# A change to a kernel

A Trainium2 kernel in raw Bass. Each change is traced through the code before it is run; then its result is given, and at the end why.

## The inputs

From the reference program:

~~~python
D_MODEL = 1024
BATCH = 1
SEQ = 256
DEPTH = 1
DEC_BATCH = 8
DEC_SEQ = 1
PAST_LEN = 256
PAGE_SIZE = 128
H_A = 4
DK_A = 128
DV_A = 128
W_A = H_A * DV_A
HGRN_CHUNK = 64
H_B = 4
DK_B = 64
DV_B = 2 * DK_B
QK_B = H_B * 2 * DK_B
W_B = H_B * DV_B
Q_BLOCK = 128
NEG_INF = -1e30
N_EXPERTS = 32
TOP_K = 4
D_FF = D_MODEL
SWIGLU_LIMIT = 7.0
SWIGLU_ALPHA = 1.702
MOE_BLOCK = 128
EPS = 1e-6
IN_SPLITS = (W_A, 2 * W_A, 3 * W_A, 4 * W_A, 4 * W_A + QK_B, 4 * W_A + 2 * QK_B,
             4 * W_A + 2 * QK_B + W_B, 4 * W_A + 2 * QK_B + W_B + D_MODEL)
D_IN = 4 * W_A + 2 * QK_B + W_B + 2 * D_MODEL
kernel_name = 'hgrn2_diffattn_moe_decoder_step'
~~~

The reference program's inputs, by name, type and shape:

~~~text
x_prompt: float32 [1, 256, 1024]
x_sample: float32 [8, 1, 1024]
cache_k: float32 [1, 20, 128, 4, 128]
cache_v: float32 [1, 20, 128, 4, 128]
state_hgrn: float32 [1, 8, 4, 128, 128]
page_table: int32 [8, 2]
c_prompt: float32 [1, 1024]
c_sample: float32 [8, 1024]
w_mod: float32 [1, 1024, 6144]
b_mod: float32 [1, 6144]
g_pre_mix: float32 [1, 1024]
g_post_mix: float32 [1, 1024]
g_pre_ffn: float32 [1, 1024]
g_post_ffn: float32 [1, 1024]
w_in: float32 [1, 1024, 5632]
hgrn_lb: float32 [2, 512]
g_hgrn: float32 [1, 4, 128]
lam_q1: float32 [1, 64]
lam_k1: float32 [1, 64]
lam_q2: float32 [1, 64]
lam_k2: float32 [1, 64]
g_subln: float32 [1, 128]
w_proj_a: float32 [1, 512, 1024]
w_proj_b: float32 [1, 512, 1024]
w_out: float32 [1, 1024, 1024]
w_router: float32 [1, 1024, 32]
b_router: float32 [1, 32]
w_gate_up: float32 [1, 32, 1024, 2048]
b_gate_up: float32 [1, 32, 2048]
w_down: float32 [1, 32, 1024, 1024]
b_down: float32 [1, 32, 1024]
~~~

## The kernel

This version passes the check below. Parts that the changes do not touch are left out, as marked.

~~~python
import math
from contextlib import ExitStack
import numpy as np
import concourse.bass as bass
from concourse import mybir
F32 = mybir.dt.float32
BF16 = mybir.dt.bfloat16
I32 = mybir.dt.int32
U32 = mybir.dt.uint32
ALU = mybir.AluOpType
ACT = mybir.ActivationFunctionType
AX = mybir.AxisListType.X
P = 128
D = 1024
KC = D // P
TP = 256
NS = 8
T = TP + NS
NCH = 3
# ... lines 20 to 22 left out
CHUNK = 64
NHC = TP // CHUNK
# ... lines 25 to 27 left out
E = 32
TOPK = 4
M = 32
MAXB = E + T * TOPK // M + 1
# ... lines 32 to 43 left out
CONST_WIDTHS = [("ident", 128), ("ones", 128), ("tri", 128), ("iota_slot", M), ("iota_e", E), ("onehot_e", E),
                ("steps", 9), ("slot", 1), ("causal", 128), ("bias", H * 384), ("scan", T),
                ("sbias", PAST + 1), ("pair", 32), ("selt", NS), ("maps", 2), ("lamc", 2)]
CONST = {}
_at = 0
for _n, _w in CONST_WIDTHS:
    CONST[_n] = (_at, _w)
    _at += _w
NCONST = _at
def constants():
    c = np.zeros((P, NCONST), np.float32)
    def put(name, a):
        at, w = CONST[name]
        c[: a.shape[0], at:at + w] = a
    p = np.arange(P)
    put("ident", np.eye(P))
# ... lines 60 to 71 left out
    put("scan", np.tile((np.arange(T) % CHUNK != 0) & (np.arange(T) < TP), (P, 1)))
# ... lines 73 to 80 left out
    put("onehot_e", (p[:, None] % E == np.arange(E)[None, :]).astype(np.float32))
# ... lines 82 to 106 left out
AUX = {n: i for i, n in enumerate(AUX_ORDER)}
# ... lines 108 to 110 left out
def build(nc, a, o):
    ctx = ExitStack()
    with ctx:
# ... lines 114 to 116 left out
        def S(name):
            if name not in sems:
                sems[name] = ctx.enter_context(nc.semaphore(name))
            return sems[name]
# ... lines 121 to 124 left out
        at = 12 * SLOT
# ... lines 126 to 140 left out
        cst = sb("cst", [P, NCONST])
# ... lines 142 to 164 left out
        PB = [ctx.enter_context(nc.psum_tensor(f"PB{i}", [P, 512], F32)) for i in range(8)]
        def C(name, rows=P):
            at, w = CONST[name]
            return cst[0:rows, at:at + w]
        ident = C("ident")
        def late_tile(i, n=H * T):
            return late[:, i * H * T:i * H * T + n]
        AQ, FG, LN, GC, KK, KD, ET, OA, OB = (
# ... lines 173 to 178 left out
        at = base + 4096 + H * T
# ... lines 180 to 210 left out
        bias_t = gates[0:E, 3 * D:4 * D]
        wr = sb("wr", [P, KC, E])
        wrA = C("scan")[:, 0:KC * E].rearrange("p (k e) -> p k e", k=KC)
        br = sb("br", [P, E])
        VC, VG1, VG2, VLB, VGA, VGB, NV = 0, 72, 80, 88, 96, 100, 101
        at += H * T
        assert at + 612 <= 8 * SLOT
        ssm = late[:, at:at + 612]
        sS = ssm[:, 0:128].rearrange("p (g r) -> p g r", g=NPG)
        sP = ssm[0:64, 128:128 + PAST + 1]
        sC = ssm[0:64, 388:420]
        sD = ssm[:, 420:516]
        self_prod = ssm[:, 516:548].rearrange("p (b h) -> p b h", b=NS)
        self_lhs = ssm[:, 548:612]
        self_lhs4 = self_lhs.rearrange("p (b h m) -> p b h m", b=NS, h=H)
        sPb = att_even[0:64, 0, 0:P]
        sm = {}
        at = 0
        for n, w in (("ssq", 3), ("rs", 3), ("lb", 12), ("omlb", 4), ("lam", 8), ("egl", 16), ("nm", 16),
                     ("l", 16), ("r", 16), ("snm", 1), ("sl", 1), ("sr", 1), ("top", 24), ("idx", 24),
                     ("idf", 24), ("ge", 12), ("gs", 3), ("gr", 3), ("g", 12), ("grel", 12),
                     ("nb", 32), ("incl", 32), ("cmp", 32), ("first", NCH), ("y2", 6), ("vaT", 32), ("vbT", 32),
                     ("osa", 32), ("osb", 32), ("gsl", 1), ("coef", 1), ("s2", 6), ("rs2", 3), ("lcon", 2 * E)):
            sm[n] = (at, w)
            at += w
        assert at <= 672, at
        def sv(n, lo=0, hi=None, rows=P, r0=0):
            s, w = sm[n]
            return small[r0:rows, s + lo:s + (w if hi is None else hi)]
        mo = {}
        modf = mod[:, :, :].rearrange("p g n -> p (g n)")
        attf = att_even[:, :, :].rearrange("p m n -> p (m n)")
        dead, _w = CONST["bias"]
# ... lines 244 to 249 stand in the diff
        b_down = [modf[:, 0:512], gpost[:, :]]
        gate_T = wr[:, :, :].rearrange("p k e -> p (k e)")[:, 0:NCH * E]
        mo["xT"] = cst[:, dead:dead + 256]
        mo["actT"] = cst[:, dead + 256:dead + 512]
        onehot = cst[:, dead + 512:dead + 896].rearrange("p (c k e) -> p c k e", c=NCH, k=TOPK)
        mask = cst[:, dead + 896:dead + 992].rearrange("p (c e) -> p c e", c=NCH)
        lg = cst[:, dead + 992:dead + 1088].rearrange("p (c e) -> p c e", c=NCH)
        picked = cst[:, dead + 1088:dead + 1472].rearrange("p (c k e) -> p c k e", c=NCH, k=TOPK)
        place = mo["Pm"].rearrange("p (c e) -> p c e", c=NCH)
        ytile = cst[:, dead:dead + D]
        mo["eqG"] = cst[:, dead + 1088:dead + 1472]
        mo["Pg"] = cst[:, dead + 512:dead + 608]
        square = modf[:, 0:D]
        ysq = modf[:, 0:512]
        ffn_scale = [(0, D, gates[:, 0:D])]
        ffn_shift = [(0, 512, tok[:, :]), (512, D, gpost[:, :])]
        ffn_scale_s = [(0, 768, attf[0:NS, :]), (768, D, C("sbias", NS)[:, 0:256])]
        ffn_shift_s = [(0, 512, modf[0:NS, 1024:1536]), (512, D, gpre[0:NS, :])]
        x1r = big[:, 3 * UNIT:3 * UNIT + NCH * D].rearrange("p (c d) -> p c d", c=NCH)
        g2r = big[:, 4 * UNIT:4 * UNIT + 2 * D].rearrange("p (s d) -> p s d", s=2)
        outr = big[:, 5 * UNIT:5 * UNIT + NCH * D].rearrange("p (c d) -> p c d", c=NCH)
        acc_of = {(0, 0): PB[0], (0, 1): PB[1], (1, 0): PB[2], (1, 1): PB[3]}
        GU = PB[4]
        DN, MISC, ACC2 = (PB[5 + ((AUX["pos"] + 1) + i) % 3] for i in range(3))
        def acc(c, half):
            return acc_of[c, half][:, :]
        def unit_slot(n):
            if n % NSLOT == NSLOT - 1:
                return hTG[:, 0:UNIT]
            return big[:, (n % NSLOT) * UNIT:(n % NSLOT + 1) * UNIT]
        def unit_landed(n):
            return S(f"w{n % NSLOT}_landed"), 16 * (n // NSLOT + 1)
        def slot(i):
# ... lines 283 to 300 left out
        def _(sp):
# ... lines 302 to 310 left out
            for dst, src in ((vrows[VC:VC + 8, :], a["c_prompt"].rearrange("a (k p) -> (a k) p", p=P)),
                             (vrows[VC + 8:VC + 72, :], a["c_sample"].rearrange("a (k p) -> (a k) p", p=P)),
                             (ident, a["consts"][:, 0:P])):
# ... lines 314 to 372 left out
            for j in range(4):
                cols = slice(j * 256, (j + 1) * 256)
# ... lines 375 to 382 left out
        def _(pool):
# ... lines 384 to 469 left out
            pool.tensor_copy(sel[:, :], C("onehot_e", 96)).then_inc(S("sel_ready"), 1)
# ... lines 471 to 475 left out
            for j in range(4):
                for half in range(2):
                    pool.dma_start(b_down[half][32 * j:32 * j + 32, :], a["b_down"][0, :, half * 512:(half + 1) * 512]
# ... lines 479 to 483 left out
        def _(pe):
# ... lines 485 to 494 left out
            def tr(out, in_, n=P):
                return pe.transpose(out, in_, ident[0:n, 0:n])
# ... lines 497 to 510 left out
            def mods_after(u, half):
                for _ in range(MODS_AFTER[2 * IN_ORDER.index(u) + half]):
# ... lines 513 to 539 left out
            def in_tok(u, *between):
                names = IN_NAMES[u]
                banks = [proj_bank(n) for n in names]
                for half in range(2):
                    w = unit("in", u, half)
                    for c in range(2):
                        for k in range(KC):
                            mm = pe.matmul(banks[c][:, half * 256:(half + 1) * 256], hT[:, k, c * P:(c + 1) * P],
                                           w[:, k * 256:(k + 1) * 256], start=(k == 0), stop=(k == KC - 1))
                        if half:
                            mm.then_inc(S("proj_full"), 1)
                        for step in between[3 * half + c]:
                            step[0](*step[1:])
                    for k in range(KC):
                        j = k % 4
                        mm = pe.matmul(banks[2][32 * j:32 * j + 32, half * 256:(half + 1) * 256], hT[:, k, T - 32:T],
                                       w[:, k * 256:(k + 1) * 256], start=(k < 4), stop=(k >= 4))
                    mm.then_inc(S("proj_full" if half else "tok_half"), 1)
                    mods_after(u, half)
                    for step in between[3 * half + 2]:
# ... lines 560 to 610 left out
            def value_rows(name):
# ... lines 612 to 614 left out
                full(pe.matmul(bank[0:NS, :], C("selt"), tok[:, :], start=True, stop=True))
            def value_cols(name):
                bank = begin(name)
                for h in range(H):
                    mm = pe.matmul(bank[:, h * NS:(h + 1) * NS], tok[:, h * P:(h + 1) * P], C("selt"),
# ... lines 620 to 656 left out
            def sample_scores():
# ... lines 658 to 663 left out
                full(pe.matmul(bank[0:64, PAST:PAST + 1], self_lhs, C("ones")[:, 0:1], start=True, stop=True))
# ... lines 665 to 680 left out
            def sample_outputs():
                bank = begin("sv")
                pe.wait_ge(S("vals_ready"), 1)
                for h in range(H):
                    mm = pe.matmul(bank[:, h * NS:(h + 1) * NS], vals[:, h * P:(h + 1) * P],
                                   C("onehot_e")[:, h:E:H], start=True, stop=True)
                full(mm)
            def state_outputs():
                bank = begin("so")
                pe.wait_ge(S("vals_ready"), 2)
                for h in range(H):
                    mm = pe.matmul(bank[:, h * NS:(h + 1) * NS], vals[:, h * P:(h + 1) * P],
                                   C("onehot_e")[:, 0:NS], start=True, stop=True)
                full(mm)
            def head_sums(branch, sq):
                for i in range(3):
                    bank = begin(f"n{branch}{i}")
                    pe.wait_ge(S(f"sq{branch}_ready"), 1)
                    full(pe.matmul(bank[:, 0:352], C("ones"), sq[:, i * 352:(i + 1) * 352], start=True, stop=True))
# ... lines 700 to 717 left out
            in_tok(6, [(rows_from, "qs", QT, slice(TP, T), NS)],
                   [(rows_from, "tok0", KT_, slice(0, P), P)],
                   [(rows_from, "tok1", KT_, slice(P, 2 * P), P)],
                   [(rows_from, "toks", KT_, slice(TP, T), NS)],
# ... lines 722 to 730 left out
            in_T(8, [(chunk_update, 0), (value_rows, "vas"), (sample_values, 1)],
                 [(chunk_update, 1), (rows_from, "kks", KK, slice(TP, T), NS)],
# ... lines 733 to 794 left out
            out_rows(0, 0).then_inc(S("yo_full"), 1)
            pe.wait_ge(S("yt_ready"), 2)
            for i in range(2):
                full(pe.matmul(begin(f"ys{i}")[0:NS, :], C("selt"), ytile[:, i * 512:(i + 1) * 512],
                               start=True, stop=True))
            out_rows(0, 1).then_inc(S("yo_full"), 1)
            x1_T(2, 0, "xs")
            out_rows(1, 0).then_inc(S("yo_full"), 1)
            x1_T(0, 2, "xa0", "xa1")
            logits(2)
            out_rows(1, 1).then_inc(S("yo_full"), 1)
            logits(0)
            x1_T(1, 4, "xb0", "xb1")
            logits(1)
            bank = begin("pos")
            for c, blocks in ((2, (2,)), (0, (2, 0)), (1, (2, 0, 1))):
                for b in blocks:
                    pe.wait_ge(S("mask_ready"), CHUNKS.index(b) + 1)
                    mm = pe.matmul(bank[:, c * E:(c + 1) * E], C("tri") if b == c else C("ones"), mask[:, b, :],
                                   start=(b == blocks[0]), stop=(b == blocks[-1]))
            full(mm)
            for b in CHUNKS:
                mm = pe.matmul(GU[:, 0:E], C("ones"), mask[:, b, :], start=(b == 2), stop=(b == 1))
            mm.then_inc(S("totals_full"), 1)
            def zero(bank, n):
                pe.matmul(bank[:, 0:n], zeros[:, :], biases[:, 0:n], start=True, stop=False)
            def down_biases():
                pe.wait_ge(S("bdown_loaded"), 16 * 8)
                pe.wait_ge(S("gate_T_ready"), 1)
                for c in range(2):
                    for half in range(2):
                        for j in range(4):
                            rows = slice(32 * j, 32 * j + 32)
# ... lines 828 to 836 stand in the diff
                for c in range(NCH):
                    for j in range(4):
                        by_row = xn[:, c, :].rearrange("t (u g i r) -> t g u r i", u=4, g=4, r=2)[:, j]
                        mm = pe.matmul(MISC[32 * j:32 * j + 32, 0:256], mo["Pm"][:, c * M:(c + 1) * M],
                                       by_row, start=(c == 0), stop=(c == NCH - 1))
                mm.then_inc(S("gathered"), 1)
# ... lines 843 to 858 stand in the diff
                    n = rows_of[c]
                    for j in range(4):
                        mm = pe.matmul(GU[32 * j:32 * j + 32, c * P:c * P + n], mo["Pg"][0:n, c * M:(c + 1) * M],
                                       ident[0:n, 0:n], start=True, stop=True, tile_position=(0, 32 * j))
                mm.then_inc(S("gates_turned"), 1)
            pe.wait_ge(S("zeros_ready"), 1)
            pe.wait_ge(S("sel_ready"), 1)
            for c in range(2):
                for half in range(2):
                    zero(acc(c, half), 512)
            pe.wait_ge(S("P_ready"), 1)
            pe.wait_ge(S("h2_ready"), NCH + 2)
            gather()
            pe.wait_ge(S("aux_free"), AUX["rt1"] + 1)
            zero(ACC2, 256)
            pe.wait_ge(S("tab_ready"), 1)
            for e in range(E):
                if e == 2:
                    down_biases()
                first = pe.value_load(tab[0:1, e:e + 1], min_val=0, max_val=MAXB)
                last = pe.value_load(tab[0:1, e + 1:e + 2], min_val=1, max_val=MAXB)
                with pe.Fori(first, last) as b:
                    pe.wait_ge(S("xT_ready"), b + 1)
                    pe.wait_ge(S("pgT_ready"), b + 1)
                    for j in range(4):
                        pe.matmul(GU[32 * j:32 * j + 32, :], sel[:, e:e + 1].to_broadcast([96, M]), groups(biases[:, :])[:, j // 2, j % 2],
                                  start=True, stop=False)
                    for u in range(4):
                        pe.wait_ge(*unit_landed(e * NU + u))
                        w = unit_slot(e * NU + u)
                        for r in range(2):
                            for j in range(4):
                                mm = pe.matmul(GU[32 * j:32 * j + 32, :], mo["xT"][:, (2 * u + r) * M:(2 * u + r + 1) * M],
                                               groups(w[:, r * 2 * D:(r + 1) * 2 * D])[:, j // 2, j % 2],
                                               start=False, stop=(u == 3 and r == 1))
                        mm.then_inc(S("w_used"), 1)
                    pe.wait_ge(S("P_ready"), b + 2)
                    pe.wait_ge(S("y_ready"), b + 1)
                    gather()
                    scatter_prompt(False)
                    scatter_samples(False)
                    pe.wait_ge(S("pg_ready"), b + 1)
                    pe.wait_ge(S("gu_free"), b + 1)
                    pe.wait_ge(S("sig_ready"), b + 1)
                    gates_T()
                    pe.wait_ge(S("actT_ready"), b + 1)
                    for u in range(2):
                        pe.wait_ge(*unit_landed(e * NU + 4 + u))
                        w = unit_slot(e * NU + 4 + u)
                        for r in range(4):
                            for half in range(2):
                                j = 2 * half + r % 2
                                mm = pe.matmul(DN[32 * j:32 * j + 32, :], mo["actT"][:, (4 * u + r) * M:(4 * u + r + 1) * M],
                                               w[:, r * D + half * 512:r * D + (half + 1) * 512],
                                               start=(u == 0 and r < 2), stop=(u == 1 and r >= 2))
                        mm.then_inc(S("w_used"), 1)
# ... lines 915 to 923 stand in the diff
            mm.then_inc(S("samples_summed"), 1)
        @block.scalar
        def _(act):
            chain = {}
            def do(ins, sem="act_link"):
                chain[sem] = chain.get(sem, 0) + 1
                ins.then_inc(S(sem), 1)
                act.wait_ge(S(sem), chain[sem])
            for dst, src in ((vrows[VG1:VG1 + 8, :], a["g_pre_mix"].rearrange("a (k p) -> (a k) p", p=P)),
                             (vrows[VG2:VG2 + 8, :], a["g_pre_ffn"].rearrange("a (k p) -> (a k) p", p=P)),
                             (vrows[VLB:VLB + 8, :], a["hgrn_lb"].rearrange("a (k p) -> (a k) p", p=P)),
                             (vrows[VGA:VGA + 4, :], a["g_hgrn"][0]),
                             (vrows[VGB:VGB + 1, :], a["g_subln"])):
                act.dma_start(dst, src).then_inc(S("small_loaded"), 16)
            act.dma_start(x[0:NS, 2, :], a["x_sample"][:, 0, :]).then_inc(S("x_loaded"), 16)
            act.wait_ge(S("vt_ready"), 1)
            do(act.activation(VTs[:, 0:72], VT[:, 0:72], ACT.Sigmoid), "csig_ready")
            act.wait_ge(S("x_loaded"), 32)
            act.wait_ge(S("ssq_zero"), 1)
            for c in range(NCH):
                n = rows_of[c]
                do(act.activation(hTf[0:n, 0:D], x[0:n, c, :], ACT.Square,
                                  accum_out=sv("ssq", c, c + 1, n)))
            do(act.activation(sv("rs"), sv("ssq"), ACT.Sqrt, scale=1.0 / D, bias=eps[:, :]), "rms_ready")
            act.wait_ge(S("vt_ready"), 2)
            do(act.activation(sv("lb", 4, 12), sv("lb", 4, 12), ACT.Exp), "lbe_ready")
            for k in range(KC):
                act.wait_ge(S("aux_full"), AUX[f"xt{k}"] + 1)
                act.wait_ge(S("aux_free"), AUX[f"xt{k}"])
                do(act.activation(hT[:, k, :], aux(f"xt{k}")[:, 0:T], ACT.Copy))
                act.nop().then_inc(S("aux_free"), 1)
            def bank(name):
                i = PROJ[name]
                act.wait_ge(S("proj_full"), i + 1)
                return PB[i % 4]
            def take(dst, name, j, func=ACT.Copy, **kw):
# ... lines 960 to 967 left out
            def take_rows(name, dst):
                for c in range(2):
                    do(act.activation(dst[:, c, :], bank(f"{name}{c}")[:, :], ACT.Copy), "proj_free")
                if name == "va":
                    act.wait_ge(S("aux_full"), AUX["vbT"] + 1)
                do(act.activation(tok[:, :], bank(f"{name}s")[:, :], ACT.Copy), "proj_free")
            for j in range(H):
                take(QT, "bq", j, scale=0.125)
                if j == 0:
                    act.dma_start(cst[:, P:], a["consts"][:, P:]).then_inc(S("cst_loaded"), 16)
# ... lines 978 to 1017 left out
            do(act.activation(sP, sP, ACT.Exp, bias=sv("snm", rows=64), accum_out=sv("sl", rows=64)), "sp_ready")
# ... lines 1019 to 1034 left out
            for i in range(3):
# ... lines 1036 to 1038 left out
                act.nop().then_inc(S("aux_free"), 1)
# ... lines 1040 to 1050 left out
            def x1T_copy(c, i, name):
                act.wait_ge(S("aux_full"), AUX[name] + 1)
                do(act.activation(hT[:, 4 * i:4 * i + 4, c * P:(c + 1) * P],
                                  aux(name)[:, :].rearrange("p (k t) -> p k t", k=4), ACT.Copy), f"x1T{c}_copied")
                act.nop().then_inc(S("aux_free"), 1)
            act.wait_ge(S("rows_stored"), 144)
            for step, c in enumerate(CHUNKS):
                n = rows_of[c]
                y_square(c, 0)
                if c == 1:
                    act.wait_ge(S("aux_free"), AUX["xa0"])
                    for i in range(2):
                        x1T_copy(0, i, f"xa{i}")
                y_square(c, 1)
                act.wait_ge(S("squares_summed"), 2 * step + 1)
                do(act.activation(sv("rs", c, c + 1, n), sv("rs", c, c + 1, n), ACT.Sqrt, scale=1.0 / D,
                                  bias=eps[0:n, :]), "roots_ready")
                for i in range(2):
                    act.wait_ge(S("x1_half"), 2 * step + i + 1)
                    cols = slice(i * 512, (i + 1) * 512)
                    do(act.activation(square[0:n, cols], x[0:n, c, cols], ACT.Square,
                                      accum_out=sv("s2", 2 * c + i, 2 * c + i + 1, n)), "squares_ready")
                act.wait_ge(S("squares_summed"), 2 * step + 2)
                do(act.activation(sv("rs2", c, c + 1, n), sv("rs2", c, c + 1, n), ACT.Sqrt, scale=1.0 / D,
                                  bias=eps[0:n, :]), "roots_ready")
                if c == 1:
                    act.wait_ge(S("aux_free"), AUX["xb1"])
                    x1T_copy(1, 1, "xb1")
            for step, c in enumerate(CHUNKS):
                n = rows_of[c]
                act.wait_ge(S("top_ready"), step + 1)
                do(act.activation(sv("ge", 4 * c, 4 * c + 4, n), sv("top", 8 * c, 8 * c + 4, n), ACT.Exp,
                                  bias=sv("gr", c, c + 1, n), accum_out=sv("gs", c, c + 1, n)), "ge_ready")
            act.wait_ge(S("tab_ready"), 1)
            nblocks = act.value_load(tab[0:1, E:E + 1], min_val=1, max_val=MAXB)
            with act.Fori(0, nblocks) as b:
                act.wait_ge(S("w_used"), b * NU + 4)
                act.activation(mo["sig"], GU[0:64, :], ACT.Sigmoid, scale=ALPHA).then_inc(S("sig_ready"), 1)
# ... lines 1089 to 1095 stand in the diff
            act.wait_ge(S("scattered"), nblocks + 2)
            for c in range(2):
                for half in range(2):
                    do(act.activation(outr[:, c, half * 512:(half + 1) * 512], acc(c, half), ACT.Square,
                                      accum_out=sv("y2", 2 * c + half, 2 * c + half + 1)), "m2_ready")
                act.wait_ge(S("m2_summed"), c + 1)
                do(act.activation(sv("rs", c, c + 1), sv("ssq", c, c + 1), ACT.Sqrt, scale=1.0 / D,
                                  bias=eps[:, :]), "mrms_ready")
            act.wait_ge(S("samples_summed"), 1)
            do(act.activation(sv("rs", 2, 3), GU[:, 0:1], ACT.Sqrt, scale=1.0 / D, bias=eps[:, :]), "mrms_ready")
            act.wait_ge(S("first_ready"), 1)
            act.dma_start(o[0][0, 0:P, :], outr[:, 0, :]).then_inc(S("out_stored"), 16)
            act.wait_ge(S("final_ready"), 1)
            act.dma_start(o[0][0, P:TP, :], outr[:, 1, :]).then_inc(S("out_stored"), 16)
            act.wait_ge(S("final_ready"), 2)
            for j in range(2, 4):
                act.dma_start(o[1][:, 0, j * 256:(j + 1) * 256], outr[32 * j:32 * j + NS, 2, 0:256]
                              ).then_inc(S("samples_stored"), 16)
            act.wait_ge(S("out_stored"), 16 * 4)
            act.wait_ge(S("samples_stored"), 16 * 4)
            act.wait_ge(S("tok_stored"), 16 * 3)
            act.wait_ge(S("st_stored"), 16)
            for h in range(2):
                act.wait_ge(S(f"s0_{h}_stored"), 32)
        @block.vector
        def _(dve):
            chain = {}
            def do(ins, sem="dve_link"):
                chain[sem] = chain.get(sem, 0) + 1
                ins.then_inc(S(sem), 1)
                dve.wait_ge(S(sem), chain[sem])
            def bank(name):
                dve.wait_ge(S("aux_full"), AUX[name] + 1)
# ... lines 1129 to 1136 left out
            def copy(out, in_, sem="dve_link"):
                do(dve.tensor_copy(out, in_), sem)
# ... lines 1139 to 1142 left out
            copy(VT[:, 0:NV], bank("vt")[:, 0:NV])
            dve.nop().then_inc(S("aux_free"), 1)
            dve.nop().then_inc(S("vt_ready"), 1)
# ... lines 1146 to 1149 left out
            dve.nop().then_inc(S("vt_ready"), 1)
# ... lines 1151 to 1158 left out
            dve.nop().then_inc(S("xn_ready"), 1)
            def mod_rows(g):
# ... lines 1161 to 1173 left out
                dve.nop().then_inc(S("mod_free"), 1)
# ... lines 1175 to 1179 left out
            def shift_cols(SH, b4, kind):
                src = b4.rearrange("p (q j r) -> p j q r", q=4, j=4)[:, 2 * kind:2 * kind + 2, :, 0:9]
                for j in range(2):
                    copy(SH[:, 4 * j:4 * j + 4, :], src[:, j])
            def free():
                dve.nop().then_inc(S("aux_free"), 1)
# ... lines 1186 to 1204 left out
            dve.nop().then_inc(S("lam_dots"), 1)
            dve.wait_ge(S("bias_loaded"), 16)
            ts(bias_f[:, D:2 * D], bias_f[:, D:2 * D], 1.0, None, ALU.add)
            for i in range(2):
                cols = slice(i * D, (i + 1) * D)
                for part in range(3):
                    copy(biases[32 * part:32 * part + 32, cols], bias_f[:, cols])
                    if part < 2:
                        copy(bias_t, biases[32 * part:32 * part + 32, cols])
                        tt(bias_f[:, cols], bias_f[:, cols], bias_t, ALU.subtract)
            def rows_out(name, dst, ready=None):
                copy(dst, bank(name)[0:dst.shape[0], 0:dst.shape[1]])
                free()
                if ready:
                    dve.nop().then_inc(S(ready), 1)
            def query(b):
# ... lines 1221 to 1225 left out
                dve.nop().then_inc(S("k_used"), 1)
            def biased(h, m):
                i = 2 * h + m
                b = bank(f"sc{h}{m}")
                at, _w = CONST["bias"]
                s = att[h % 2]
                tt(s[:, m, :], b[:, 0:384], cst[:, at + h * 384:at + (h + 1) * 384], ALU.add)
# ... lines 1233 to 1235 left out
                dve.nop().then_inc(S("s_ready"), 1)
            def difference(h):
# ... lines 1238 to 1245 left out
                dve.nop().then_inc(S("pd_ready"), 1)
            def probs(h):
                copy(pr(h), bank(f"pt{h}")[:, 0:384])
                free()
            def out_b(h):
                copy(OB[:, h, 0:TP], bank(f"ob{h}")[:, 0:TP])
                free()
            def out_a(h):
                copy(OA[:, h, 0:TP], bank(f"oa{h}")[:, 0:TP])
# ... lines 1255 to 1286 left out
            dve.nop().then_inc(S("f_ready"), 1)
# ... lines 1288 to 1291 left out
            for h in range(H):
                do(dve.tensor_tensor_scan(GC[:, h, :], C("scan"), LN[:, h, :], 0.0, ALU.mult, ALU.add))
            dve.nop().then_inc(S("gc_ready"), 1)
            probs(1)
            for h in range(H):
                last = GC[:, h, CHUNK - 1:TP:CHUNK].unsqueeze(2).to_broadcast([P, NHC, CHUNK])
                tt(LN[:, h, 0:TP].rearrange("p (c t) -> p c t", c=NHC), last,
                   GC[:, h, 0:TP].rearrange("p (c t) -> p c t", c=NHC), ALU.subtract)
            dve.nop().then_inc(S("gd_ready"), 1)
# ... lines 1301 to 1304 left out
            dve.nop().then_inc(S("hg_qk"), 1)
# ... lines 1306 to 1309 left out
            for m in range(2):
                ts(self_lhs4[:, :, :, m], self_prod, C("maps")[:, m:m + 1], None, ALU.mult)
            dve.nop().then_inc(S("self_ready"), 1)
            out_b(1)
            tt(sP, bank("ss")[0:64, 0:PAST + 1], C("sbias", 64), ALU.add)
            free()
            do(dve.tensor_reduce(sv("snm", rows=64), sP, AX, ALU.max, negate=True))
            dve.nop().then_inc(S("ss_ready"), 1)
            dve.wait_ge(S("egl_ready"), 1)
            tt(LN[:, :, 0:TP], LN[:, :, 0:TP], KK[:, :, 0:TP], ALU.mult)
            dve.nop().then_inc(S("hg_k2"), 1)
# ... lines 1321 to 1324 left out
            do(dve.reciprocal(sv("sr", rows=64), sv("sl", rows=64)))
            lamc = C("lamc", 64)
            stt(sv("coef", rows=64), lamc[:, 1:2], sv("lam", 4, 5, 64), lamc[:, 0:1], ALU.mult, ALU.add)
            tt(sv("sr", rows=64), sv("sr", rows=64), sv("coef", rows=64), ALU.mult)
            ts(sC, C("pair", 64), sv("sr", rows=64), None, ALU.mult)
            copy(sPb, sP[:, PAST:PAST + 1].to_broadcast([64, P]))
            dve.nop().then_inc(S("pair_ready"), 1)
            for c in range(2):
                copy(ET_rows[:, c, :], bank(f"kt{c}")[:, :], "k2_rows")
                free()
            copy(sD, bank("pd")[:, 0:96])
            free()
            copy(own_cols, sD[:, 0:64].rearrange("p (g b h) -> p b g h", g=NPG, b=NS), "spread_ready")
            dve.wait_ge(S("gsig_ready"), 1)
            tt(agT[:, :, :], agT[:, :, :], OA[:, :, :], ALU.mult)
            for c in range(2):
                b = bank(f"as{c}")
                for h in range(H):
                    do(dve.copy_predicated(A_rows[:, c, h, :], C("causal").bitcast(U32), b[:, h * P:(h + 1) * P]))
                free()
            def chunk_state(c):
                b = bank(f"kv{c}")
                for h in range(H):
                    kv = b[:, h * P:(h + 1) * P]
                    if c == 0:
                        copy(SA[:, 0, h, :], kv)
# ... lines 1351 to 1354 left out
            def diagonal(h):
                tt(vm, vas[:, h * P:(h + 1) * P].unsqueeze(1).to_broadcast([NS, NS, P]),
                   ident[0:NS, 0:NS].unsqueeze(2).to_broadcast([NS, NS, P]), ALU.mult, "vm_ready")
            def sample_state(h):
# ... lines 1359 to 1366 left out
                dve.nop().then_inc(S("s0_ready"), 1)
            def head_sum(branch, msf):
                for i in range(3):
                    cols = slice(i * 352, (i + 1) * 352)
                    ts(msf[:, cols], bank(f"n{branch}{i}")[:, 0:352], 1.0 / DV, None, ALU.mult)
                    free()
                dve.nop().then_inc(S("ms_ready"), 1)
            def head_norm(branch, OT, ms, msf):
# ... lines 1375 to 1380 left out
                dve.nop().then_inc(S("oF_ready"), 1)
            chunk_state(0)
            copy(vas[:, :], bank("vas")[0:NS, :])
# ... lines 1384 to 1386 left out
            copy(tok[0:NS, :], bank("kks")[0:NS, :])
# ... lines 1388 to 1391 left out
            dve.nop().then_inc(S("state_ready"), 1)
# ... lines 1393 to 1398 left out
            copy(vals, PB[4][:, :], "vals_ready")
            do(dve.memset(queries, 0.0))
            copy(own_queries, AQ[:, :, TP:T].rearrange("p h b -> p b h"), "spread_ready")
# ... lines 1402 to 1407 left out
            dve.nop().then_inc(S("ob_ready"), 1)
# ... lines 1409 to 1420 left out
            copy(vals, PB[4][:, :], "vals_ready")
            b = bank("so")
            copy(OA[:, :, TP:T], b[:, 0:H * NS].rearrange("p (h b) -> p h b", h=H))
            free()
            dve.nop().then_inc(S("oa_ready"), 1)
# ... lines 1426 to 1445 left out
            for i in range(2):
                copy(ytile[:, i * 512:(i + 1) * 512], PB[2 + i][:, :], "yt_ready")
            def y_gain(c, i):
# ... lines 1449 to 1451 left out
                cols = slice(i * 512, (i + 1) * 512)
# ... lines 1453 to 1456 left out
            def residual(c):
# ... lines 1458 to 1462 left out
                for i in range(2):
                    cols = slice(i * 512, (i + 1) * 512)
                    stt(x[0:n, c, cols], xn[0:n, c, cols], sv("rs", c, c + 1, n), x[0:n, c, cols], ALU.mult, ALU.add,
                        "x1_half")
                dve.nop().then_inc(S("x1_ready"), 1)
# ... lines 1468 to 1474 left out
            def h2_rows(c):
# ... lines 1476 to 1481 left out
                dve.nop().then_inc(S("h2_ready"), 1)
            def read_logits(c):
                n = rows_of[c]
                at = E if c == 2 else 0
                stt(lg[0:n, c, :], bank(f"rt{c}")[0:n, 0:E], sv("rs2", c, c + 1, n), sv("lcon", at, at + E, n),
# ... lines 1487 to 1489 left out
            def route(c):
                n = rows_of[c]
                do(dve.max(sv("top", 8 * c, 8 * c + 8, n), lg[0:n, c, :]))
                ts(sv("gr", c, c + 1, n), sv("top", 8 * c, 8 * c + 1, n), -1.0, None, ALU.mult)
                dve.nop().then_inc(S("top_ready"), 1)
                do(dve.max_index(sv("idx", 8 * c, 8 * c + 8, n).bitcast(U32), sv("top", 8 * c, 8 * c + 8, n), lg[0:n, c, :]))
                copy(sv("idf", 8 * c, 8 * c + 8, n), sv("idx", 8 * c, 8 * c + 8, n).bitcast(U32))
                tt(onehot[0:n, c, :, :], C("iota_e", n).unsqueeze(1).to_broadcast([n, TOPK, E]),
# ... lines 1498 to 1504 left out
            do(dve.memset(cst[:, dead + 512:dead + 1088], 0.0))
# ... lines 1506 to 1512 left out
            dve.nop().then_inc(S("xsT_ready"), 1)
# ... lines 1514 to 1522 left out
            copy(hT[:, 0:4, P:2 * P], bank("xb0")[:, :].rearrange("p (k t) -> p k t", k=4), "x1T1_ready")
# ... lines 1524 to 1529 left out
            iota = C("iota_slot").unsqueeze(1).to_broadcast([P, NCH * TOPK, M])
            eq3 = mo["eq"].rearrange("p (g m) -> p g m", m=M)
            g3 = sv("grel").unsqueeze(2).to_broadcast([P, NCH * TOPK, M])
            ge3 = sv("ge").unsqueeze(2).to_broadcast([P, NCH * TOPK, M])
            eq_sum = mo["eq"].rearrange("p (c k m) -> p c m k", c=NCH, k=TOPK)
            P3 = mo["Pm"].rearrange("p (c m) -> p c m", c=NCH)
            eqG3 = mo["eqG"].rearrange("p (g m) -> p g m", m=M)
            eqG_sum = mo["eqG"].rearrange("p (c k m) -> p c m k", c=NCH, k=TOPK)
            Pg3 = mo["Pg"].rearrange("p (c m) -> p c m", c=NCH)
            pos = bank("pos")[:, 0:NCH * E].rearrange("p (c e) -> p c e", c=NCH)
            stt(sv("first"), pos[:, :, 0], 1.0, mask[:, :, 0], ALU.add, ALU.mult)
            do(dve.scalar_tensor_tensor(P3, C("iota_slot").unsqueeze(1).to_broadcast([P, NCH, M]), 1.0,
                                        sv("first").unsqueeze(2).to_broadcast([P, NCH, M]), ALU.add, ALU.is_equal), "P_ready")
            over = mo["eq"][:, 0:9 * E].rearrange("p (e s) -> p e s", e=E)
            dve.wait_ge(S("totals_full"), 1)
            tt(over, GU[:, 0:E].unsqueeze(2).to_broadcast([P, E, 9]),
               C("steps").unsqueeze(1).to_broadcast([P, E, 9]), ALU.is_gt)
            do(dve.tensor_reduce(sv("nb"), over, AX, ALU.add))
            do(dve.tensor_tensor_scan(sv("incl"), C("ones")[:, 0:E], sv("nb"), 0.0, ALU.mult, ALU.add))
            do(dve.memset(tab[0:1, :], 0))
            copy(tab[0:1, 1:E + 1], sv("incl", rows=1))
            ts(used_tab[0:1, :], sv("incl", rows=1), -1.0, float(NU), ALU.add, ALU.mult)
            dve.nop().then_inc(S("tab_ready"), 1)
            dve.wait_ge(S("gathered"), 1)
            dve.transpose(mo["xT"], MISC[:, 0:256]).then_inc(S("xT_ready"), 1)
            do(dve.memset(mo["y"], 0.0), "y_ready")
            do(dve.memset(mo["PgT"], 0.0), "pgT_ready")
            dve.nop().then_inc(S("gates_turned"), 1)
            tt(sv("cmp"), sv("incl"), sv("nb"), ALU.subtract)
            stt(place, sv("cmp").unsqueeze(1).to_broadcast([P, NCH, E]), float(M), pos, ALU.mult, ALU.add)
            free()
            tt(picked, onehot, place.unsqueeze(2).to_broadcast([P, NCH, TOPK, E]), ALU.mult)
            do(dve.tensor_reduce(sv("g", 0, 2 * TOPK), picked[:, 0:2, :, :].rearrange("p c k e -> p (c k) e"), AX, ALU.add))
            do(dve.tensor_reduce(sv("g", 2 * TOPK, 3 * TOPK, NS), picked[0:NS, 2, :, :], AX, ALU.add))
            copy(sv("grel"), sv("g"))
            do(dve.tensor_tensor(eq3, iota, g3, ALU.is_equal))
            for step, c in enumerate(CHUNKS):
                n = rows_of[c]
                dve.wait_ge(S("ge_ready"), step + 1)
                do(dve.reciprocal(sv("gs", c, c + 1, n), sv("gs", c, c + 1, n)))
                ts(sv("ge", 4 * c, 4 * c + 4, n), sv("ge", 4 * c, 4 * c + 4, n), sv("gs", c, c + 1, n), None, ALU.mult)
# ... lines 1571 to 1577 stand in the diff
                dve.tensor_scalar(sv("grel"), sv("grel"), float(-M), None, ALU.add).then_inc(S("grel_moved"), 1)
                dve.wait_ge(S("eqG_ready"), b + 1)
                dve.wait_ge(S("grel_moved"), b + 1)
                dve.tensor_tensor(eq3, iota, g3, ALU.is_equal).then_inc(S("eq_ready"), 1)
                dve.wait_ge(S("eq_ready"), b + 1)
                dve.wait_ge(S("gathered"), b + 1)
                dve.tensor_reduce(P3, eq_sum, AX, ALU.add).then_inc(S("P_ready"), 1)
                dve.wait_ge(S("gates_turned"), b + 1)
                dve.tensor_reduce(Pg3, eqG_sum, AX, ALU.add).then_inc(S("pg_ready"), 1)
                dve.wait_ge(S("w_used"), b * NU + 4)
                dve.tensor_scalar(mo["lin"], GU[64:128, :], 1.0 + LIMIT, 1.0 - LIMIT, ALU.min, ALU.max
                                  ).then_inc(S("lin_ready"), 1)
                dve.wait_ge(S("lin_ready"), b + 1)
                dve.wait_ge(S("sig_ready"), b + 1)
                dve.scalar_tensor_tensor(mo["lin"], GU[0:64, :], LIMIT, mo["lin"], ALU.min, ALU.mult
                                         ).then_inc(S("gu_free"), 1)
                dve.wait_ge(S("gu_free"), b + 1)
                for h in range(2):
                    cols = slice(h * 256, (h + 1) * 256)
                    mm = dve.scalar_tensor_tensor(act_rows[64 * h:64 * h + 64, :], mo["sig"][:, cols], SIG_MAX,
                                                  mo["lin"][:, cols], ALU.min, ALU.mult)
                mm.then_inc(S("act_ready"), 1)
                dve.wait_ge(S("act_ready"), b + 1)
                dve.transpose(mo["actT"].rearrange("p (k m) -> p k m", m=M),
# ... lines 1602 to 1607 stand in the diff
                dve.wait_ge(S("m2_ready"), 2 * c + 3)
                tt(sv("ssq", c, c + 1), sv("y2", 2 * c, 2 * c + 1), sv("y2", 2 * c + 1, 2 * c + 2), ALU.add,
                   "m2_summed")
                dve.wait_ge(S("mrms_ready"), c + 1)
                do(dve.reciprocal(sv("rs", c, c + 1), sv("rs", c, c + 1)))
                for half in range(2):
                    cols = slice(half * 512, (half + 1) * 512)
                    stt(outr[:, c, cols], acc(c, half), sv("rs", c, c + 1), g2r[:, 0, cols], ALU.mult, ALU.mult)
                if c == 0:
                    dve.nop().then_inc(S("scaled"), 1)
                else:
                    tt(outr[:, c, :], outr[:, c, :], x1r[:, c, :], ALU.add)
                    dve.nop().then_inc(S("final_ready"), 1)
            dve.wait_ge(S("mrms_ready"), 3)
            do(dve.reciprocal(sv("rs", 2, 3), sv("rs", 2, 3)))
            stt(outr[:, 2, 0:256], ACC2[:, 0:256], sv("rs", 2, 3), g2r[:, 1, 0:256], ALU.mult, ALU.mult)
            tt(outr[:, 2, 0:256], outr[:, 2, 0:256], x1r[:, 2, 0:256], ALU.add)
            dve.nop().then_inc(S("final_ready"), 1)
_INS = ["x_prompt", "x_sample", "cache_k", "cache_v", "state_hgrn", "page_table", "c_prompt", "c_sample",
        "w_mod", "b_mod", "g_pre_mix", "g_post_mix", "g_pre_ffn", "g_post_ffn", "w_in", "hgrn_lb", "g_hgrn",
        "lam_q1", "lam_k1", "lam_q2", "lam_k2", "g_subln", "w_proj_a", "w_proj_b", "w_out",
        "w_router", "b_router", "w_gate_up", "b_gate_up", "w_down", "b_down"]
_OUTS = [(1, TP, D), (NS, 1, D), (1, 1, TP, H, DV), (1, 1, TP, H, DV), (1, 1, H, P, DV),
         (1, NS, 1, H, DV), (1, NS, 1, H, DV), (1, NS, H, P, DV)]
def kernel(**inputs):
    import concourse.bacc as bacc
    from concourse.bass_utils import run_bass_kernel_spmd
    nc = bacc.Bacc("TRN2", target_bir_lowering=False, num_devices=1)
    arrays, aps = {}, {}
    given = {n: np.ascontiguousarray(inputs[n]) for n in _INS}
    given["consts"] = constants()
    for name, v in given.items():
        arrays[f"in_{name}"] = v
        aps[name] = nc.dram_tensor(f"in_{name}", v.shape, mybir.dt.from_np(v.dtype), kind="ExternalInput").ap()
# ... lines 1642 to 1645 left out
~~~

## The check

Each version is built for the chip and then run in the instruction-level simulator with its race detector on. The run must end, and the outputs must be finite and agree with the reference within bounds. A version can fail by a data race, a semaphore race, a deadlock, NaN or inf, wrong values, a read of memory that it has not written, or a refusal by the build. The simulator fills memory that was never written with NaN and refuses most reads of bytes that still belong to an earlier tile.

## Change 1, to the kernel above

~~~diff
--- before.py
+++ after.py
@@ -244,6 +244,7 @@
         mo["glu"], mo["lin"], mo["sig"] = (modf[0:64, i * 512:(i + 1) * 512] for i in range(3))
         act_rows = modf[:, 2 * 512:2 * 512 + 256]
         mo["y"] = tok[:, :]
+        mo["y_part"] = cst[:, CONST["scan"][0] - 64:CONST["scan"][0] + 448]
         mo["eq"] = attf[:, 0:NCH * TOPK * M]
         mo["Pm"] = attf[:, 384:384 + NCH * M]
         mo["PgT"] = attf[:, 480:480 + T]
@@ -828,9 +829,10 @@
                             pe.matmul(acc(c, half)[rows, :], gate_T[rows, c * E:(c + 1) * E], b_down[half][rows, :],
                                       start=False, stop=False, tile_position=(32 * j, 32 * j))
                 for j in range(4):
-                    pe.matmul(ACC2[32 * j:32 * j + 32, 0:256], gate_T[0:32, 2 * E:3 * E],
-                              b_down[j // 2][0:32, (j % 2) * 256:(j % 2 + 1) * 256],
-                              start=False, stop=False, tile_position=(0, 32 * j))
+                    rows = slice(32 * j, 32 * j + 32)
+                    pe.matmul(ACC2[rows, 0:256], gate_T[rows, 2 * E:3 * E],
+                              b_down[j // 2][rows, (j % 2) * 256:(j % 2 + 1) * 256],
+                              start=False, stop=False, tile_position=(32 * j, 32 * j))
             def groups(row):
                 return row.rearrange("p (t u h j c) -> p t j h u c", t=2, u=2, h=2, j=2)
             def gather():
@@ -843,16 +845,16 @@
             def scatter_prompt(last, chunks=(0, 1)):
                 for c in chunks:
                     for half in range(2):
-                        mm = pe.matmul(acc(c, half), mo["PgT"][64 * half:64 * half + 64, c * P:(c + 1) * P],
-                                       mo["y"][64 * half:64 * half + 64, :], start=False, stop=last,
-                                       tile_position=(64 * half, 0))
+                        rows = slice(64 * half + 32 * c, 64 * half + 32 * c + 32)
+                        mm = pe.matmul(acc(c, half), mo["PgT"][rows, c * P:(c + 1) * P], mo["y"][rows, :],
+                                       start=False, stop=last, tile_position=(64 * half + 32 * c, 0))
                 return mm
             def scatter_samples(last):
                 for j in range(4):
-                    rows = slice(64 * (j // 2), 64 * (j // 2) + 64)
+                    rows = slice(32 * j, 32 * j + 32)
                     mm = pe.matmul(ACC2[32 * j:32 * j + NS, 0:256], mo["PgT"][rows, TP:T],
                                    mo["y"][rows, (j % 2) * 256:(j % 2 + 1) * 256], start=False, stop=last,
-                                   tile_position=(64 * (j // 2), 32 * j))
+                                   tile_position=(32 * j, 32 * j))
                 mm.then_inc(S("scattered"), 1)
             def gates_T():
                 for c in range(NCH):
@@ -915,9 +917,9 @@
             nblocks = pe.value_load(tab[0:1, E:E + 1], min_val=1, max_val=MAXB)
             pe.wait_ge(S("y_ready"), nblocks + 1)
             pe.wait_ge(S("pgT_ready"), nblocks + 1)
-            scatter_prompt(True, (0,))
+            pe.matmul(GU[0:32, 0:P], C("onehot_e"), ident, start=True, stop=True)
             scatter_samples(True)
-            scatter_prompt(True, (1,)).then_inc(S("scattered"), 1)
+            scatter_prompt(True).then_inc(S("scattered"), 1)
             pe.wait_ge(S("m2_ready"), 1)
             for j in range(4):
                 mm = pe.matmul(GU[32 * j:32 * j + 32, 0:1], C("onehot_e"), sv("y2", 4, 5), start=True, stop=True)
@@ -1089,7 +1091,8 @@
                 act.wait_ge(S("gates_turned"), b + 2)
                 act.activation(mo["PgT"], GU[:, 0:T], ACT.Copy).then_inc(S("pgT_ready"), 1)
                 act.wait_ge(S("w_used"), b * NU + NU)
-                act.activation(mo["y"], DN[:, :], ACT.Copy).then_inc(S("y_ready"), 1)
+                act.wait_ge(S("y_ready"), b + 1)
+                act.activation(mo["y_part"], DN[:, :], ACT.Copy).then_inc(S("y_copied"), 1)
             do(act.activation(sv("sl"), eps[:, :], ACT.Sqrt))
             act.wait_ge(S("scattered"), nblocks + 1)
             do(act.activation(outr[:, 2, 0:256], ACC2[:, 0:256], ACT.Square, accum_out=sv("y2", 4, 5)), "m2_ready")
@@ -1571,7 +1574,10 @@
                 pick = picked[:, c, :, :]
                 tt(pick[0:n], onehot[0:n, c, :, :], sv("ge", 4 * c, 4 * c + 4, n).unsqueeze(2).to_broadcast([n, TOPK, E]), ALU.mult)
                 do(dve.tensor_reduce(lg[0:n, c, :], pick[0:n].rearrange("p k e -> p e k"), AX, ALU.add))
-            do(dve.transpose(gate_T, lg.rearrange("p c e -> p (c e)")), "gate_T_ready")
+            do(dve.transpose(gate_T, lg.rearrange("p c e -> p (c e)")))
+            for j in range(1, 4):
+                copy(gate_T[32 * j:32 * j + 32, 2 * E:3 * E], gate_T[0:32, 2 * E:3 * E])
+            dve.nop().then_inc(S("gate_T_ready"), 1)
             nblocks = dve.value_load(tab[0:1, E:E + 1], min_val=1, max_val=MAXB)
             with dve.Fori(0, nblocks) as b:
                 dve.tensor_tensor(eqG3, eq3, ge3, ALU.mult).then_inc(S("eqG_ready"), 1)
@@ -1602,6 +1608,11 @@
                               act_rows.rearrange("p (u i r) -> p u r i", u=2, r=4)).then_inc(S("actT_ready"), 1)
                 dve.wait_ge(S("gathered"), b + 2)
                 dve.transpose(mo["xT"], MISC[:, 0:256]).then_inc(S("xT_ready"), 1)
+                dve.wait_ge(S("y_copied"), b + 1)
+                for j in range(4):
+                    rows, other = slice(32 * j, 32 * j + 32), slice(32 * (j ^ 1), 32 * (j ^ 1) + 32)
+                    mm = dve.tensor_tensor(mo["y"][rows, :], DN[rows, :], mo["y_part"][other, :], ALU.add)
+                mm.then_inc(S("y_ready"), 1)
             dve.wait_ge(S("x1_back"), 80)
             dve.wait_ge(S("g2_loaded"), 80)
             for c in range(2):
~~~

### Trace

1. Hunks in diff order.
 - `y_part`: a new view of `cst`, 512 columns from `scan` start minus 64.
 - `down_biases`: ACC2 matmuls move to row tiles 32j, reading `gate_T[rows, 2E:3E]` and `b_down[..][rows]`.
 - `scatter_prompt`: contraction goes from 64 rows to 32, at 64*half+32*c.
 - `scatter_samples`: contraction goes from 64 rows to 32, at 32j.
 - PE tail: a GU matmul replaces the early chunk-0 scatter, and both chunks follow the samples.
 - Scalar loop: DN is copied to `y_part` after a `y_ready` wait, raising `y_copied`.
 - Vector, before its loop: copies replicate the sample gates into row groups 1 to 3.
 - Vector, end of loop: four adds produce `mo["y"]` and raise `y_ready`.

2. Where does `y_part` lie? Widths with M=E=32, H=4, T=264, PAST=256: ident 0, ones 128, tri 256, iota_slot 384, iota_e 416, onehot_e 448, steps 480, slot 489, causal 490, bias 618, scan 2154, sbias 2418, pair 2675. So `y_part` is 2090 to 2602. Within the dead bias area, `eqG` and `picked` end at dead+1472 = 618+1472 = 2090, so they touch without overlap. `ytile` ends at 1642.

3. Is anything in 2090..2602 still live? `wrA` is in scan (2154..2410), and `ffn_scale_s` uses sbias 2418..2674 on 8 rows. `wrA` by its name feeds `logits`, whose body is left out; its calls stand in PE program order before `pos`. The scalar write follows `act.wait_ge(S("w_used"), b * NU + NU)`, raised by PE matmuls much later in order. The sample scale belongs to the h2 stage on the vector engine, and PE waited `h2_ready` to NCH+2 before gathering. Both uses precede the first write. `C("scan")` and `C("sbias", 64)` appear otherwise only in the early phases. Readers in omitted lines cannot be inspected, but no printed late line names these columns.

4. Is the arithmetic preserved? The down matmuls use `j = 2 * half + r % 2`, so DN rows 0..31 hold half 0 even r, 32..63 half 0 odd r, 64..95 half 1 even, 96..127 half 1 odd. The adds use partner j^1: pairs (0,1) and (2,3). Each `y` row group therefore holds the full sum of half j//2, twice. Prompt: half=1, c=1 reads rows 96..127, which is half 1. Samples: j=2 reads rows 64..95, half 1, columns 0..255. The former 64-row contraction added both partials; 32 rows now suffice. `gates_T` writes `GU[32*j...]` for all four j, and PgT copies all 128 rows, so each group has the gates.

5. Do the bias matmuls see proper gates? The 32x32 block transpose puts sample gates only in `gate_T[0:32, 64:96]`; `lg` rows 8 and up for c=2 were zeroed by the memset covering dead+512..1088. The copies put that block in rows 32, 64, 96. `b_down` is loaded to all four groups (`32 * j`, both halves). Each copy goes through `do`, which waits for completion, so the `nop` raising `gate_T_ready` follows finished data. The PE wait for 1 is still met once.

6. Handshake on `y`, trip 0. The memset leaves `y_ready`=1. PE waits 1, scatters zeros, later finishes the down matmuls, w_used=NU. Scalar: w_used≥NU, y_ready≥1, copies, y_copied=1. Vector waits 1, adds, y_ready=2. Trip 5: PE waits y_ready 6 and scatters block 4; scalar needs 6, so the adds of trip 4 have read `y_part`; vector waits y_copied 6 and raises y_ready to 7. Last trip nblocks-1 raises it to nblocks+1, exactly the tail wait. All increments of `y_ready` are now from the vector engine, and `y_copied` has one incrementer, so no wait is met by a mixed set.

7. Can the vector write `y` while PE reads it? The scatter is before the down matmuls in PE order, and the Trainium skill's TensorE page says MATMULs complete in program order; w_used at NU then covers it, carried through `y_copied`. Only the fourth add increments. The ScalarE/VectorE queues are strict FIFO, and the passing `act_ready` covers its h=0 instruction in the same form. That form is a precedent for how the check counts it.

8. DN bank: the scalar read precedes the vector reads by `y_copied`. PE next writes DN in trip b+1 after `y_ready`≥b+2, raised by the final add. No two engines meet in this bank.

9. Deadlock? At the end of trip b the vector has already raised actT_ready b+1 and xT_ready b+2. PE needs nothing further from it to finish the down matmuls; scalar needs gates_turned b+2, given by PE in trip b, and y_ready b+1, given in trip b-1. The chain ends.

10. Operand rules. Each add has one PSUM input and one SBUF input. The Trainium skill's VectorE section bars two SBUF inputs in different quadrants, and its PSUM page allows one PSUM tensor input; both are respected. Outputs go to `tok` in SBUF. The gate copies have a single input; `lin` from `GU[64:128]` already moves partitions.

11. Row tiles. The prompt scatters use tiles 0, 64, 32, 96 on four different banks. Sample scatters put row tile j into quadrant j of ACC2, so no two row tiles share a bank and quadrant; measured collisions are for one bank × quadrant. `down_biases` already ran (32j, 32j) into one bank. From `down_biases` (row tiles j) to a later prompt scatter into the same banks lie full-row GU matmuls of a trip, or, with no trips left, the new tail GU matmul and sample scatters. Is matmul completion in order enough there? The full-array matmul with K=128 uses every row group, which separates them.

12. Tail matmul: `C("onehot_e")` [128,32], `ident` [128,128], output [32,128]; legal. GU was last read by scalar for PgT, and `pgT_ready` nblocks+1 was waited. Nothing reads its result; GU is rewritten with start=True after `m2_ready`, and scalar reads column 0 after `samples_summed`.

13. `scattered`: nblocks from the loop, nblocks+1 after samples, nblocks+2 after the prompt. Scalar squares ACC2 at nblocks+1 while PE writes PB0..3, other banks; the accumulators are read at nblocks+2. The accumulation flags still end with stop on both chunks.

14. Weighing: no fault was found. The riskiest new access is the scalar write of `y_part` against the previous trip's partner reads, closed by `act.wait_ge(S("y_ready"), b + 1)`. Residual doubt lies in omitted uses of scan and sbias columns and in row-tile rules of the builder. The forecast is a pass.

Verdict before the run: it passes the check (chance of passing: 87 in 100).

### Result

The version passed the check. It also gave the right result on a Trainium2 chip.

## Why change 1 passed

A near version failed with a data race:

~~~text
PsumBankConflict: PSUM bank conflict (core 0): PE WRITE(PB7) and the earlier PE WRITE(PB7) both use PSUM bank 7, partitions 32-63, and nothing orders them: the earlier instruction is PE instruction #1053 and engine PE is only synchronized with PE instructions through #1035. PSUM collision: two Tensor Engine matmuls from different row tiles (stationary operands at SBUF partitions 32 and 0, tiling mode 32x32) write the same PSUM bank quadrant (partitions 32-39 and 32-63) without ordering. The PE array runs different row tiles of one tiling mode concurrently; on trn2 this is NRT error 1004 (PSUM_COLLISION) at 4 or more fp32 columns per matmul and silently wrong sums at 1-2 columns.
[cut]
~~~

From that version to this one:

~~~diff
--- before.py
+++ after.py
@@ -830,7 +830,8 @@
                                       start=False, stop=False, tile_position=(32 * j, 32 * j))
                 for j in range(4):
-                    pe.matmul(ACC2[32 * j:32 * j + 32, 0:256], gate_T[0:32, 2 * E:3 * E],
-                              b_down[j // 2][0:32, (j % 2) * 256:(j % 2 + 1) * 256],
-                              start=False, stop=False, tile_position=(0, 32 * j))
+                    rows = slice(32 * j, 32 * j + 32)
+                    pe.matmul(ACC2[rows, 0:256], gate_T[rows, 2 * E:3 * E],
+                              b_down[j // 2][rows, (j % 2) * 256:(j % 2 + 1) * 256],
+                              start=False, stop=False, tile_position=(32 * j, 32 * j))
             def groups(row):
                 return row.rearrange("p (t u h j c) -> p t j h u c", t=2, u=2, h=2, j=2)
@@ -1574,5 +1575,8 @@
                 tt(pick[0:n], onehot[0:n, c, :, :], sv("ge", 4 * c, 4 * c + 4, n).unsqueeze(2).to_broadcast([n, TOPK, E]), ALU.mult)
                 do(dve.tensor_reduce(lg[0:n, c, :], pick[0:n].rearrange("p k e -> p e k"), AX, ALU.add))
-            do(dve.transpose(gate_T, lg.rearrange("p c e -> p (c e)")), "gate_T_ready")
+            do(dve.transpose(gate_T, lg.rearrange("p c e -> p (c e)")))
+            for j in range(1, 4):
+                copy(gate_T[32 * j:32 * j + 32, 2 * E:3 * E], gate_T[0:32, 2 * E:3 * E])
+            dve.nop().then_inc(S("gate_T_ready"), 1)
             nblocks = dve.value_load(tab[0:1, E:E + 1], min_val=1, max_val=MAXB)
             with dve.Fori(0, nblocks) as b:
~~~

The place most easily broken is bank ACC2. The change cuts the sample scatters to 32 contraction rows at `tile_position=(32 * j, 32 * j)`, so they run in the 32x32 mode that the sample bias matmuls use.

The deciding rule comes from the message, and the PSUM skill page agrees: two matmuls from different row tiles of one tiling mode must not write one bank × quadrant unordered. `pe.matmul(ACC2[rows, 0:256], gate_T[rows, 2 * E:3 * E],` with `tile_position=(32 * j, 32 * j)` gives quadrant j the same row tile in bias and scatter. The `copy(gate_T[32 * j:32 * j + 32, 2 * E:3 * E], gate_T[0:32, 2 * E:3 * E])` loop supplies those rows before `gate_T_ready`.

The near version kept `tile_position=(0, 32 * j)` for the bias. The message names operands at partitions 32 and 0 writing 32-39 and 32-63 of PB7. It names no source lines; the pair is likely the j=1 scatter (NS = 8 rows) and the earlier j=1 bias matmul (PE instruction #1053), with PB7 likely ACC2.

The old bias lines also stand in the passing kernel before the change. There the scatter took 64 rows at `(64 * (j // 2), 32 * j)`, a different tiling mode, which is what likely protected it.

The trace in hindsight. The forecast was right. Step 11 decided it in part: "Sample scatters put row tile j into quadrant j of ACC2" is the fact that matters, but the step never sets it against the moved ACC2 bias matmuls.

Its "uses every row group, which separates them" is false as an ordering rule for the race detector. The near version has the same GU matmuls between bias and scatter on every path, and the message still says "nothing orders them". The prompt pair in PB0 to PB3 differs in tiling mode (32x32 bias, 32 rows by 128 columns scatter), which likely protects it.

Step 3 rested on left-out lines and step 7 partly on precedent. The pass settles step 14's doubts about row tiles and the `scan` and `sbias` columns for this run.

To carry over. When a change narrows a matmul's contraction rows, its tiling mode can change: check every other matmul of the same tiling mode into the same PSUM bank and quadrant for the same row tile, and do not count an intervening full-row matmul into another bank as ordering.
